# Two-layer transformer with sparse and latent attention and routed experts

A Trainium2 kernel in raw Bass, and a series of changes to it. Each change is traced through the code, then its result is given.

The kernel runs two transformer layers over 256 tokens, with attention first and then one shared expert and 64 routed experts. The sync engine streams expert weights into the four slots of `ring`, the GpSimd queue streams the other weights into `mring`, and the tensor engine puts its small work items alternately into two `work` banks. The routed experts run in windows. In each window the vector engine compares `rank` with `con("iota")` to build selection matrices, and the tensor engine gathers tokens, applies an expert and scatters the weighted result into banks 4 to 7. Counting semaphores such as `y_full`, `y_copied`, `work_full` and `work_free` order the engines, and `link` makes the vector engine wait for its own previous result.

## The inputs

The reference program's inputs, by name, type and shape:

~~~text
x: float32 [1, 256, 1024]
l0_w_in: float32 [1024, 1720]
l0_nsa_pe_k: float32 [32, 64]
l0_nsa_pe_v: float32 [32, 64]
l0_nsa_cmp_k1: float32 [2048, 128]
l0_nsa_cmp_k2: float32 [128, 64]
l0_nsa_cmp_v1: float32 [2048, 128]
l0_nsa_cmp_v2: float32 [128, 64]
l0_mla_q_norm: float32 [256]
l0_mla_w_uq: float32 [256, 768]
l0_mla_kv_norm: float32 [128]
l0_mla_w_ukv: float32 [128, 1024]
l0_w_out: float32 [1024, 1024]
l0_ln1_g: float32 [1024]
l0_ln1_b: float32 [1024]
l0_router: float32 [1024, 64]
l0_router_bias: float32 [64]
l0_exp_gate: float32 [64, 1024, 256]
l0_exp_up: float32 [64, 1024, 256]
l0_exp_down: float32 [64, 256, 1024]
l0_sh_gate: float32 [1024, 256]
l0_sh_up: float32 [1024, 256]
l0_sh_down: float32 [256, 1024]
l0_ln2_g: float32 [1024]
l0_ln2_b: float32 [1024]
l1_w_qkv: float32 [1024, 3072]
l1_w_out: float32 [1024, 1024]
l1_ln1_g: float32 [1024]
l1_ln1_b: float32 [1024]
l1_router: float32 [1024, 64]
l1_router_bias: float32 [64]
l1_exp_gate: float32 [64, 1024, 256]
l1_exp_up: float32 [64, 1024, 256]
l1_exp_down: float32 [64, 256, 1024]
l1_sh_gate: float32 [1024, 256]
l1_sh_up: float32 [1024, 256]
l1_sh_down: float32 [256, 1024]
l1_ln2_g: float32 [1024]
l1_ln2_b: float32 [1024]
~~~

## The kernel

This version passes the check below. Parts that the changes do not touch are left out, as marked.

~~~python
from contextlib import ExitStack
import numpy as np
import concourse.bass as bass
from concourse import mybir
F32 = mybir.dt.float32
BF16 = mybir.dt.bfloat16
I32 = mybir.dt.int32
ALU = mybir.AluOpType
ACT = mybir.ActivationFunctionType
AX = mybir.AxisListType
P = 128
T = 256
NT = T // P
D = 1024
KD = D // P
HD = 64
G, R = 2, 4
CMP_LEN, CMP_STRIDE = 32, 16
N_CMP = (T - CMP_LEN) // CMP_STRIDE + 1
NC = 16
QR, KVR, NOPE, ROPE_D = 256, 128, 64, 32
QK = NOPE + ROPE_D
W_IN = 1720
E_N, FF, TOPG = 64, 256, 4
CAP = 64
RING = 4
SLOT = 2 * KD * FF + (FF // P) * D
CH = KD * 512
MR = 3
ALPHA = 4.0 ** 0.25
LN_EPS, RMS_EPS = 1e-5, 1e-6
NEG = -1e30
HIDE = -3e38
C_Q, C_KC, C_VC, C_KS, C_VS, C_KW, C_VW, C_GATE, C_CQ, C_CKV, C_KR = (
    0, 512, 640, 768, 896, 1024, 1152, 1280, 1304, 1560, 1688)
IN_CHUNKS = [(0, 512), (512, 512), (1024, 512), (1536, W_IN - 1536)]
CONST = {}
# ... lines 38 to 42 left out
N_CONST = _at
N_MASK = 256 + NT * 128
def work_items(layer):
    quad = [(a, b) for a in range(NT) for b in range(2)]
    w = [("xT",) + q for q in quad]
    if layer == 0:
        w += [("proj", c, t) for c in range(4) for t in range(NT)]
        w += [("qT",) + q for q in quad] + [("kT", 0), ("kT", 1), ("kcvc",), ("hid", 0), ("hid", 1), ("cq",), ("ckv",),
                                            ("kcmp",), ("kcmpT",)]
        w += [("uq",) + q for q in quad] + [("ukv",) + q for q in quad]
        w += [("mqT",) + q for q in quad] + [("mkT",) + q for q in quad]
    else:
        for half in range(2):
            w += [("proj", half * 3 + c, t) for c in range(3) for t in range(NT)]
            w += [("qT", half) + q for q in quad] + [("kT", half) + q for q in quad]
    w += [("mixT",) + q for q in quad] + [("out",) + q for q in quad]
    w += [("yT",) + q for q in quad] + [("router",), ("rank",)]
    return w
WORK = {}
for _l in range(2):
    for _n in work_items(_l):
        WORK[(_l,) + _n] = len(WORK)
LAST_USE = [(0, "proj", c, 1) for c in range(4)] + [(0, "hid", 1), (0, "ukv", 1, 1), (0, "out", 0, 1), (0, "out", 1, 1),
                                                     (0, "router")]
LAST_USE += [(1, "proj", c, 1) for c in range(6)] + [(1, "out", 0, 1), (1, "out", 1, 1), (1, "router")]
GROUP = [(0, (0, 1, 2, 3)), (1, (0, 1)), (1, (2, 3)), (0, (4, 5, 6, 7)), (1, (4, 5)), (1, (6, 7))]
UNITS = {}
_u = 0
for _g in ("sel", "win", "cmp", "mla", "h0", "h1"):
    UNITS[_g] = _u
    _u += NT if _g == "cmp" else len(GROUP)
def build(nc, A, table, masks, peT, out):
    ctx = ExitStack()
    with ctx:
        def sb(name, shape, dt=F32):
            return ctx.enter_context(nc.sbuf_tensor(name, shape, dt))
        def sem(name):
            return ctx.enter_context(nc.semaphore(name))
        bank = [ctx.enter_context(nc.psum_tensor(f"bank{i}", [P, 512], F32)) for i in range(8)]
# ... lines 82 to 110 left out
        def view(at, n):
            return scratch[:, at:at + n]
# ... lines 113 to 122 left out
        def kv_pairs(t):
            return proj[:, t, C_KC:C_KC + 256].rearrange("p (g a d) -> p a g d", g=G, a=2)
# ... lines 125 to 148 left out
        def rt(i):
            return rout[:, i * 128:(i + 1) * 128]
# ... lines 151 to 160 left out
        def con(name):
            a, w = CONST[name]
            return cst[:, a:a + w]
# ... lines 164 to 166 left out
        def wg(s):
            return ring[:, s, 0:KD * FF].rearrange("p (k f) -> p k f", k=KD)
        def wu(s):
            return ring[:, s, KD * FF:2 * KD * FF].rearrange("p (k f) -> p k f", k=KD)
        def wd(s):
            return ring[:, s, 2 * KD * FF:SLOT].rearrange("p (j d) -> p j d", j=FF // P)
# ... lines 173 to 195 left out
        picked_ready = sem("picked_ready")
        dve_chain = sem("dve_chain")
        act_chain = sem("act_chain")
        sh_gu = sem("sh_gu")
        sh_silu = sem("sh_silu")
        sh_h = sem("sh_h")
        out_done = sem("out_done")
        L = [dict((n, sem(f"{n}_{l}")) for n in (
            "slot0", "slot1", "slot2", "slot3", "shared_done", "sel_ready", "xg_full", "xg_copied", "selT_full",
            "selT_copied", "gu_full", "silu_done", "h_ready", "y_full", "y_copied", "window_done", "sel_chain"))
             for l in range(2)]
        def value(stage):
            n = WORK[stage]
            return n % 2, n // 2
        block = ctx.enter_context(nc.Block())
        p_names = ("l0_", "l1_")
        ROPED = {}
        for i, n in enumerate(("q", "k", "kv_lat", "blocks", "cmpk", "vbd", "mlaq", "mlak", "q0", "k0", "q1", "k1")):
            ROPED[n] = i + 1
        @block.sync
        def _(sp):
            sp.dma_start(x[:, :, :], A["x"][0].rearrange("(t p) d -> p t d", p=P)).then_inc(const_in, 16)
            sp.dma_start(cst[:, :], table).then_inc(const_in, 16)
            sp.dma_start(scratch[:, 0:N_MASK], masks).then_inc(const_in, 16)
            sp.dma_start(pe_sb[:, :], peT).then_inc(const_in, 16)
            windows = 0
            for l in range(2):
                S, pre = L[l], p_names[l]
                slot = [S[f"slot{i}"] for i in range(RING)]
                def load(s, g_src, u_src, d_src):
                    sp.dma_start(wg(s), g_src.rearrange("(p k) f -> p k f", k=KD)).then_inc(slot[s], 16)
                    sp.dma_start(wu(s), u_src.rearrange("(p k) f -> p k f", k=KD)).then_inc(slot[s], 16)
                    sp.dma_start(wd(s), d_src.rearrange("(j p) d -> p j d", p=P)).then_inc(slot[s], 16)
                def load_expert(s, e):
                    if isinstance(e, int):
                        load(s, A[pre + "exp_gate"][e], A[pre + "exp_up"][e], A[pre + "exp_down"][e])
                    else:
                        load(s, *(A[pre + n][bass.ds(e, 1)].rearrange("a k f -> (a k) f")
                                  for n in ("exp_gate", "exp_up", "exp_down")))
                if l == 0:
                    sp.wait_ge(chunk_in[2], 16)
                else:
                    sp.wait_ge(L[0]["window_done"], windows)
                load(0, A[pre + "sh_gate"], A[pre + "sh_up"], A[pre + "sh_down"])
                load_expert(1, 0)
                for h in range(2):
                    b, v = value((l, "mixT", 1, h))
                    sp.wait_ge(work_free[b], v + 1)
                load_expert(2, 1)
                load_expert(3, 2)
                sp.wait_ge(routed, l + 1)
                windows = sp.value_load(nwin_i[0:1, 0:1], min_val=1, max_val=4)
                sp.wait_ge(S["shared_done"], 1)
                with sp.Fori(0, windows) as w:
                    with sp.Fori(0, 15) as i:
                        for j in range(4):
                            sp.wait_ge(S["y_full"], w * (2 * E_N) + i * 8 + 2 * j)
                            load_expert(j, i * 4 + (j + 3))
                    sp.wait_ge(S["y_full"], w * (2 * E_N) + 2 * 60)
                    load_expert(0, E_N - 1)
                    with sp.If(w + 1 < windows):
                        for j in range(3):
                            sp.wait_ge(S["y_full"], w * (2 * E_N) + 2 * (61 + j))
                            load_expert(j + 1, j)
            sp.wait_ge(x_ready, 4 * NT)
            sp.dma_start(out[0].rearrange("(t p) d -> p t d", p=P), x[:, :, :]).then_inc(out_done, 16)
            sp.wait_ge(out_done, 16)
        @block.gpsimd
        def _(pool):
            c = 0
            def next_chunk():
                nonlocal c
                if c >= MR:
                    b, v = value(LAST_USE[c - MR])
                    pool.wait_ge(work_full[b], v + 1)
                c += 1
                return (c - 1) % MR
            def columns(src, a, w):
                s = next_chunk()
                pool.dma_start(mring[:, s, 0:KD * w].rearrange("p (k n) -> p k n", k=KD),
                               src[:, a:a + w].rearrange("(p k) n -> p k n", k=KD)).then_inc(chunk_in[s], 16)
            def norm_params(l, which, n):
                if n:
                    pool.wait_ge(ln_used, n)
                for i, k in enumerate("gb"):
                    pool.dma_start(lnp[:, i, :], A[f"l{l}_ln{which}_{k}"].partition_broadcast(P)).then_inc(ln_in, 16)
            for l in range(2):
                pre = p_names[l]
                if l == 0:
                    for a, w in IN_CHUNKS:
                        columns(A[pre + "w_in"], a, w)
                    norm_params(0, 1, 0)
                    s = next_chunk()
                    for i, k in enumerate(("cmp_k1", "cmp_v1")):
                        pool.dma_start(mring[64 * i:64 * i + 64, s, :].rearrange("p (l n) -> p l n", n=P),
                                       A[pre + "nsa_" + k].rearrange("(l d) n -> d l n", d=HD)).then_inc(chunk_in[s], 16)
                    s = next_chunk()
                    m = mring[:, s, :]
                    pool.dma_start(m[:, 0:1536].rearrange("p (k n) -> p k n", k=2),
                                   A[pre + "mla_w_uq"].rearrange("(p k) n -> p k n", k=2)).then_inc(chunk_in[s], 16)
                    pool.dma_start(m[:, 1536:2560], A[pre + "mla_w_ukv"]).then_inc(chunk_in[s], 16)
                    pool.dma_start(m[:, 2560:2624], A[pre + "nsa_cmp_k2"]).then_inc(chunk_in[s], 16)
                    pool.dma_start(m[:, 2624:2688], A[pre + "nsa_cmp_v2"]).then_inc(chunk_in[s], 16)
                    pool.dma_start(m[:, 2688:2944], A[pre + "mla_q_norm"].partition_broadcast(P)).then_inc(chunk_in[s], 16)
                    pool.dma_start(m[:, 2944:3072], A[pre + "mla_kv_norm"].partition_broadcast(P)).then_inc(chunk_in[s], 16)
                else:
                    for n in range(6):
                        if n == 2:
                            pool.wait_ge(routed, 1)
                        columns(A[pre + "w_qkv"], (n % 3) * D + (n // 3) * 512, 512)
                    norm_params(1, 1, 2)
                for n in range(2):
                    columns(A[pre + "w_out"], n * 512, 512)
                s = next_chunk()
                pool.dma_start(mring[:, s, 0:512].rearrange("p (k n) -> p k n", k=KD),
                               A[pre + "router"].rearrange("(p k) n -> p k n", k=KD)).then_inc(chunk_in[s], 16)
                pool.dma_start(mring[:, s, 512:576], A[pre + "router_bias"].partition_broadcast(P)).then_inc(chunk_in[s], 16)
                norm_params(l, 2, 2 * l + 1)
        CHUNKS = [16] * 4 + [32, 96, 16, 16, 32] + [16] * 8 + [32]
        chunk_value = [sum(CHUNKS[i] for i in range(n % MR, n + 1, MR)) for n in range(len(CHUNKS))]
        def chunk_landed(eng, n):
            eng.wait_ge(chunk_in[n % MR], chunk_value[n])
            return mring[:, n % MR, :]
        @block.tensor
        def _(pe):
            mm = pe.matmul
            def open_work(stage):
                b, v = value(stage)
                if v:
                    pe.wait_ge(work_free[b], v)
                return work[b]
            def close_work(ins, stage):
                ins.then_inc(work_full[value(stage)[0]], 1)
            def copied(stage):
                b, v = value(stage)
                pe.wait_ge(work_free[b], v + 1)
            def transposed(l, name, src):
                for t in range(NT):
                    for kh in range(2):
                        w = open_work((l, name, t, kh))
                        for i in range(4):
                            ins = pe.transpose(w[:, i * P:(i + 1) * P], src[:, t, 4 * kh + i::KD], ident)
                        close_work(ins, (l, name, t, kh))
            def head_transposes(stages, src, width, needs=None):
                for t in range(NT):
                    for half in range(2):
                        w = open_work(stages + (t, half))
                        for i in range(4):
                            ins = pe.transpose(w[0:width, i * P:(i + 1) * P], src(t, 4 * half + i), ident)
                        close_work(ins, stages + (t, half))
# ... lines 346 to 361 left out
            def unit_scores(u, qt, heads, q, k):
                nk = (qt + 1) * P
                mask = maskb[:, 128 - 128 * qt:256] if qt else maskb[:, 128:256]
                reps = len(heads)
                scores(u, mask.unsqueeze(1).broadcast_to([P, reps, nk]),
                       [(i * nk, (i + 1) * nk, q(h, qt), k(h, nk)) for i, h in enumerate(heads)])
            def unit_transposes(u, n):
                pe.wait_ge(s_exp, u + 1)
                if u >= 2:
                    pe.wait_ge(s_ptcopy, u - 1)
                for i in range(n):
                    ins = pe.transpose(pt_bank[u % 2][:, i * P:(i + 1) * P], p_sb[:, u % 2, i * P:(i + 1) * P], ident)
                ins.then_inc(s_pt, 1)
            def unit_values(u, qt, heads, v):
                pe.wait_ge(s_ptcopy, u + 1)
                for i, h in enumerate(heads):
# ... lines 378 to 382 left out
            def attention(name, ocopies, q, k, v):
                u0 = UNITS[name]
                for n in range(len(GROUP) + 2):
                    if n < len(GROUP):
                        unit_scores(u0 + n, *GROUP[n], q, k)
                    if 1 <= n <= len(GROUP):
                        unit_transposes(u0 + n - 1, 4)
                    if n >= 2:
                        if n == 2 and ocopies:
                            pe.wait_ge(s_ocopy, ocopies)
                        unit_values(u0 + n - 2, *GROUP[n - 2], v)
            pe.wait_ge(const_in, 64)
            for l in range(2):
                S = L[l]
# ... lines 397 to 402 left out
                if l == 0:
# ... lines 404 to 427 left out
                    pe.wait_ge(masks_cast, 1)
                    def q_nsa(h, qt):
                        return qT[0:HD, h, qt * P:(qt + 1) * P]
                    attention("sel", 0, q_nsa, lambda h, nk: kTn[:, 0, h // R, 0:nk],
                              lambda h, kb: proj[:, kb, C_VS + h // R * HD:C_VS + (h // R + 1) * HD])
                    m = chunk_landed(pe, 4)
                    pe.wait_ge(roped, ROPED["blocks"])
                    for kind in range(2):
                        w = open_work((0, "hid", kind))
                        for i in range(CMP_LEN):
                            a = 64 * kind
                            ins = mm(w[:, 0:32], m[a:a + 64, i * P:(i + 1) * P],
                                     blocks[a:a + 64, i].rearrange("p g c -> p (g c)"),
                                     start=(i == 0), stop=(i == CMP_LEN - 1))
                        close_work(ins, (0, "hid", kind))
                    pe.wait_ge(roped, ROPED["kv_lat"])
                    w = open_work((0, "cq"))
                    for k in range(2):
                        for t in range(NT):
                            ins = pe.transpose(w[:, k * T + t * P:k * T + (t + 1) * P], cqn[:, t, k::2], ident)
                    close_work(ins, (0, "cq"))
# ... lines 449 to 488 left out
                    pe.wait_ge(roped, ROPED["vbd"])
                    pe.wait_ge(s_ocopy, 2 * NT)
                    for qt in range(NT):
                        pe.wait_ge(s_ptcopy, u0 + qt + 1)
                        mm(o_bank[qt][:, :], pt_sb[:, (u0 + qt) % 2, 0:P], vbd.rearrange("p h d -> p (h d)"),
                           start=True, stop=True).then_inc(s_pv, 1)
                    pe.wait_ge(roped, ROPED["mlaq"])
                    head_transposes((0, "mqT"), lambda t, h: mlaq[:, t, h, :], QK)
# ... lines 497 to 507 left out
                else:
# ... lines 509 to 524 left out
                    ocopies = 6 * NT
                pe.wait_ge(s_ocopy, ocopies)
                transposed(l, "mixT", mix)
                for t in range(NT):
# ... lines 529 to 543 left out
                close_work(ins, (l, "router"))
                pe.wait_ge(S["slot0"], 48)
                for b, mat in enumerate((wg(0), wu(0))):
                    for j in range(2):
# ... lines 548 to 560 left out
                for j in range(2):
                    for t in range(NT):
                        for n in range(2):
                            ins = mm(bank[4 + 2 * t + n][:, :], h_sh[:, j, t * P:(t + 1) * P],
                                     wd(0)[:, j, n * 512:(n + 1) * 512], start=(j == 0), stop=False,
                                     skip_group_check=True)
                ins.then_inc(S["shared_done"], 1)
                pe.wait_ge(routed, l + 1)
                copied((l, "rank"))
                windows = pe.value_load(nwin_i[0:1, 0:1], min_val=1, max_val=4)
                def gather(at, b):
                    pe.wait_ge(S["sel_ready"], at + 1)
                    for k in range(KD):
                        for t in range(NT):
                            ins = mm(bank[0][:, k * CAP:(k + 1) * CAP], x[:, t, k::KD], sel[:, b, t, :],
                                     start=(t == 0), stop=(t == NT - 1))
                    ins.then_inc(S["xg_full"], 1)
                def await_xg(at):
                    pe.wait_ge(S["xg_copied"], at + 1)
                    mm(bank[0][:, T:T + CAP], ident, ident[:, 0:CAP], start=True, stop=True)
                def turn_sel(at, b):
                    for t in range(NT):
                        ins = pe.transpose(bank[0][0:CAP, t * P:(t + 1) * P], selg[:, b, t, :], ident)
                    ins.then_inc(S["selT_full"], 1)
                def gate_up(at, s, slot_value):
                    pe.wait_ge(S["xg_copied"], at + 1)
                    pe.wait_ge(S[f"slot{s}"], slot_value)
                    for i, mat in enumerate((wg(s), wu(s))):
# ... lines 589 to 594 left out
                def down(at, s):
                    pe.wait_ge(S["h_ready"], at + 1)
                    for n in range(2):
                        for j in range(2):
                            ins = mm(s_bank[n][0:CAP, :], h_sb[:, j, :], wd(s)[:, j, n * 512:(n + 1) * 512],
                                     start=(j == 0), stop=(j == 1))
                        ins.then_inc(S["y_full"], 1)
                def scatter(at, b, gathered=None):
                    pe.wait_ge(S["y_copied"], at * 2 + 2)
                    pe.wait_ge(S["selT_copied"], at + 1)
                    for t in range(NT):
                        for n in range(2):
                            if gathered is not None and t == n == 1:
                                pe.wait_ge(S["xg_copied"], gathered + 1)
                            ins = mm(bank[4 + 2 * t + n][:, :], selT[:, b, t, :], y_sb[:, n * 512:(n + 1) * 512],
                                     start=False, stop=False, skip_group_check=True)
                    return ins
                def expert(w, i, j, first=False, last=False):
                    at = w * E_N + i * 4 + j
                    gate_up(at, (j + 1) % RING, w * (48 * E_N // RING) + i * 48 + 48 * (1 + (j == 3)))
                    s = (j + 1) % RING
                    if not last:
                        pe.wait_ge(S["selT_copied"], at + 1)
                        gather(at + 1, (j + 1) % 2)
                    if not first:
                        scatter(at - 1, (j - 1) % 2, None if last else at + 1)
                    else:
                        await_xg(at + 1)
                    if not last:
                        turn_sel(at + 1, (j + 1) % 2)
                    down(at, s)
                with pe.Fori(0, windows) as w:
# ... lines 627 to 635 left out
                    for j in range(4):
                        expert(w, 15, j, last=(j == 3))
                    scatter(base + (E_N - 1), 1).then_inc(S["window_done"], 1)
        @block.scalar
        def _(act):
            cp = ACT.Copy
            def full(stage):
                b, v = value(stage)
                act.wait_ge(work_full[b], v + 1)
                return work[b]
            def free(ins, stage):
                ins.then_inc(work_free[value(stage)[0]], 1)
            def take(stage, dst, src=lambda w: w[:, :], scale=1.0):
                free(act.activation(dst, src(full(stage)), cp, scale=scale), stage)
# ... lines 650 to 666 left out
            def wait_groups(n):
                act.wait_ge(s_ocopy, n)
            def roots(n, count):
                act.wait_ge(var_ready, n)
                act.activation(std[:, 0:count], var[:, 0:count], ACT.Sqrt).then_inc(act_std, 1)
            n_var = 0
            for l in range(2):
                S = L[l]
                for kh in range(2):
                    take((l, "xT", 0, kh), xT[:, 4 * kh:4 * kh + 4, 0:P], lambda w: w[:, :].rearrange("p (k n) -> p k n", k=4))
                if l == 0:
# ... lines 678 to 698 left out
                    act.wait_ge(act_hid, 1)
                    act.activation(hz, hy, ACT.Exp, scale=-2.0 * (2.0 / np.pi) ** 0.5).then_inc(act_gate, 1)
                    take((0, "cq"), mix[:, :, 512:768], lambda w: w[:, :].rearrange("p (k n) -> p k n", k=2))
                    take((0, "ckv"), mix[:, 0, 768:1024], lambda w: w[:, 0:T])
# ... lines 703 to 750 left out
                def take_xg(at):
                    act.wait_ge(S["xg_full"], at + 1)
                    act.activation(xg, bank[0][:, :].rearrange("p (k c) -> p k c", k=KD), cp).then_inc(S["xg_copied"], 1)
                def take_selT(at, b):
                    act.wait_ge(S["selT_full"], at + 1)
                    act.activation(selT[:, b, :, :], bank[0][0:CAP, 0:T].rearrange("p (t n) -> p t n", t=NT), cp)\
                       .then_inc(S["selT_copied"], 1)
                def silu(at):
                    act.wait_ge(S["gu_full"], at + 1)
                    act.activation(sil, bank[1][:, 0:2 * CAP], ACT.Silu).then_inc(S["silu_done"], 1)
                def take_y(at):
                    act.wait_ge(S["y_full"], at * 2 + 2)
                    act.activation(y_sb[:, 512:1024], s_bank[1][0:CAP, :], cp).then_inc(S["y_copied"], 1)
                def expert(base, i, j, last=False):
                    at = base + i * 4 + j
                    silu(at)
                    if not last:
                        take_xg(at + 1)
                        take_selT(at + 1, (j + 1) % 2)
                    take_y(at)
# ... lines 771 to 779 left out
                for t in range(NT):
                    n_var += 1
                    roots(n_var, 1)
        @block.vector
        def _(dve):
            chain = 0
            n_std = n_ln = n_o = 0
            tt, ts, stt = dve.tensor_tensor, dve.tensor_scalar, dve.scalar_tensor_tensor
            def link(ins):
                nonlocal chain
                chain += 1
                ins.then_inc(dve_chain, 1)
                dve.wait_ge(dve_chain, chain)
            def full(stage):
                b, v = value(stage)
                dve.wait_ge(work_full[b], v + 1)
                return work[b]
            def copied(stage):
                b, v = value(stage)
                dve.wait_ge(work_free[b], v + 1)
            def free(ins, stage):
                ins.then_inc(work_free[value(stage)[0]], 1)
            def take(stage, dst, src=lambda w: w[:, :], scale=None):
                s = src(full(stage))
                free(dve.tensor_copy(dst, s) if scale is None else ts(dst, s, scale, None, ALU.mult), stage)
            def rope(dst, src, tab, nh, d):
# ... lines 806 to 809 left out
                def bc(v, n):
                    return v.unsqueeze(1).broadcast_to([np_, nh, n])
# ... lines 812 to 814 left out
                return tt(dst, a, b, ALU.add)
            def heads(v, nh):
                return v.rearrange("p (h n) -> p h n", h=nh)
            def unit_max(name, n):
                u = UNITS[name] + n
                dve.wait_ge(s_scores, u + 1)
                qt, hs = GROUP[n]
                dve.tensor_reduce(negmax[:, u % 2, 0:len(hs)], heads(s_bank[u % 2][:, :], len(hs)), AX.X, ALU.max,
                                  negate=True).then_inc(s_max, 1)
            def unit_turn(u, w=512):
                dve.wait_ge(s_pt, u + 1)
                if u >= 2:
                    dve.wait_ge(s_pv, u - 1)
                dve.tensor_copy(pt_sb[:, u % 2, 0:w], pt_bank[u % 2][:, 0:w]).then_inc(s_ptcopy, 1)
            def attention(name, finish):
                u0 = UNITS[name]
                for n in range(len(GROUP) + 1):
                    if n < len(GROUP):
                        unit_max(name, n)
                    if n:
                        unit_turn(u0 + n - 1)
                dve.wait_ge(s_exp, u0 + 6)
                link(dve.reciprocal(wgt[:, :, :], rsum[:, :, :]))
                finish(u0 + 6)
            def take_o(upto, col, gate, first):
                nonlocal n_o
                if gate is not None:
                    link(tt(wgt[:, :, :], wgt[:, :, :], gates[:, :, gate * 8:gate * 8 + 8], ALU.mult))
                dve.wait_ge(s_pv, upto)
                for t in range(NT):
                    o = heads(o_bank[t][:, :], 8)
                    w = wgt[:, t, :].unsqueeze(2).broadcast_to([P, 8, HD])
                    m = heads(mix[:, t, col:col + 512], 8)
                    if first:
                        tt(m, o, w, ALU.mult).then_inc(s_ocopy, 1)
                    else:
                        a = heads(tmp[:, t, :], 8)
                        link(tt(a, o, w, ALU.mult))
                        tt(m, m, a, ALU.add).then_inc(s_ocopy, 1)
                n_o += NT
                dve.wait_ge(s_ocopy, n_o)
            def residual(t, n, src):
                xs = x[:, t, n * 512:(n + 1) * 512]
                return stt(xs, xs, ALPHA, src, ALU.mult, ALU.add)
            def layer_norm():
                nonlocal n_std, n_ln
                for t in range(NT):
# ... lines 862 to 865 left out
                    if n_std + t:
                        dve.wait_ge(act_std, n_std + t)
                    ts(var[:, 0:1], mv[:, t, 1:2], LN_EPS, None, ALU.add).then_inc(var_ready, 1)
                    dve.wait_ge(act_std, n_std + t + 1)
                    link(dve.reciprocal(rstd[:, 0:1], std[:, 0:1]))
                    link(ts(x[:, t, :], x[:, t, :], mv[:, t, 0:1], rstd[:, 0:1], ALU.subtract, ALU.mult))
                    if t == 0:
                        dve.wait_ge(ln_in, 32 * (n_ln + 1))
                    link(tt(x[:, t, :], x[:, t, :], lnp[:, 0, :], ALU.mult))
                    ins = tt(x[:, t, :], x[:, t, :], lnp[:, 1, :], ALU.add)
                    ins.then_inc(x_ready, 1)
                dve.wait_ge(x_ready, (n_ln + 1) * NT)
                dve.engine_nop().then_inc(ln_used, 1)
                n_std += NT
                n_ln += 1
# ... lines 881 to 883 left out
            for l in range(2):
                S = L[l]
                for kh in range(2):
                    take((l, "xT", 1, kh), xT[:, 4 * kh:4 * kh + 4, P:T], lambda w: w[:, :].rearrange("p (k n) -> p k n", k=4))
                if l == 0:
# ... lines 889 to 892 left out
                    for t in range(NT):
                        ins = rope(heads(qr[:, t, :], 8), heads(proj[:, t, C_Q:C_Q + 512], 8), rope64[:, t], 8, HD)
                        link(ins)
                    dve.engine_nop().then_inc(roped, 1)
                    dve.tensor_copy(kv_pairs(1), full((0, "proj", 1, 1))[:, 0:256].rearrange("p (a g d) -> p a g d", a=2, g=G))
                    take((0, "proj", 1, 1), proj[:, 1, C_KS:C_KW], lambda b: b[:, 256:512])
# ... lines 899 to 903 left out
                    for t in range(NT):
                        for i, a in enumerate((C_KS, C_KW)):
                            link(rope(heads(kr0[:, t, i * P:(i + 1) * P], 2), heads(proj[:, t, a:a + P], 2), rope64[:, t], 2, HD))
                    dve.engine_nop().then_inc(roped, 1)
                    for t in range(NT):
                        for i, (a, w) in enumerate(((C_CQ, QR), (C_CKV, KVR))):
                            link(dve.tensor_tensor_reduce(tmp[:, 0, 0:w], proj[:, t, a:a + w], proj[:, t, a:a + w], 1.0 / w,
                                                          RMS_EPS, ALU.mult, ALU.add, var[:, 2 * t + i:2 * t + i + 1]))
                    dve.engine_nop().then_inc(var_ready, 1)
                    dve.wait_ge(act_std, 1)
                    n_std = 1
                    link(dve.reciprocal(rstd[:, :], std[:, :]))
                    m5 = chunk_landed(dve, 5)
                    for t in range(NT):
                        for i, (a, w, g, dst) in enumerate(((C_CQ, QR, 2688, cqn), (C_CKV, KVR, 2944, ckvn))):
                            link(stt(dst[:, t, :], proj[:, t, a:a + w], rstd[:, 2 * t + i:2 * t + i + 1],
                                     m5[:, g:g + w], ALU.mult, ALU.mult))
                    dve.engine_nop().then_inc(roped, 1)
                    dve.wait_ge(act_gate, 1)
                    link(ts(gates[:, :, :], gates[:, :, :], 1.0, None, ALU.add))
# ... lines 924 to 930 left out
                    for g in range(G):
                        for hl in range(2):
                            a = kcvcT[:, g, hl * 16:hl * 16 + N_CMP * 16].rearrange("p (c l) -> p l c", l=16)
                            ins = tt(blocks[:, hl * 16:hl * 16 + 16, g, 0:N_CMP], a,
                                     pe_sb[:, hl * 16:hl * 16 + 16].unsqueeze(2).broadcast_to([P, 16, N_CMP]), ALU.add)
                            link(ins)
                    dve.engine_nop().then_inc(roped, 1)
                    def finish_first(col, gate, first):
                        return lambda upto: take_o(upto, col, gate, first)
                    attention("sel", finish_first(0, 1, True))
                    for kind in range(2):
                        take((0, "hid", kind), hx[:, 32 * kind:32 * kind + 32], lambda w: w[:, 0:32])
                    for kind in range(2):
                        copied((0, "hid", kind))
                    link(tt(hy, hx, hx, ALU.mult))
                    link(ts(hy, hy, 0.044715, 1.0, ALU.mult, ALU.add))
                    link(tt(hy, hy, hx, ALU.mult))
                    dve.engine_nop().then_inc(act_hid, 1)
                    dve.wait_ge(act_gate, 2)
                    link(ts(hz, hz, 1.0, None, ALU.add))
# ... lines 951 to 953 left out
                    link(dve.tensor_copy(tmp[:, 0, 0:128].rearrange("p (g r c) -> p g r c", g=G, r=R),
                                    hk[:, 32:64].rearrange("p (g c) -> p g c", g=G).unsqueeze(2).broadcast_to([P, G, R, NC])))
                    dve.engine_nop().then_inc(hid_in, 1)
                    w = full((0, "kcmp"))
                    dve.tensor_copy(kc, w[0:32, 0:64])
                    free(dve.tensor_copy(vrep, w[:, 64:128]), (0, "kcmp"))
                    copied((0, "kcmp"))
                    link(rope(kcr.unsqueeze(1), kc.unsqueeze(1), ropec, 1, HD))
                    dve.engine_nop().then_inc(roped, 1)
                    link(tt(vbd, vrep.unsqueeze(1).broadcast_to([P, 8, HD]),
                            con("diag").unsqueeze(2).broadcast_to([P, 8, HD]), ALU.mult))
                    dve.engine_nop().then_inc(roped, 1)
                    take((0, "kcmpT"), kcmpT, lambda w: w[0:64, 0:32])
                    for half in range(2):
                        take((0, "uq", 1, half), mlaq[:, 1, 4 * half:4 * half + 4, :],
                             lambda w: w[:, 0:384].rearrange("p (h n) -> p h n", h=4), scale=QK ** -0.5)
                    for half in range(2):
                        take((0, "ukv", 1, half), ukv[:, 1, half * 512:(half + 1) * 512])
                    u0 = UNITS["cmp"]
                    for qt in range(NT):
                        dve.wait_ge(s_scores, u0 + qt + 1)
                        s = heads(s_bank[(u0 + qt) % 2][:, 0:P], 8)
                        link(dve.tensor_reduce(negmax[:, qt, 0:8], s, AX.X, ALU.max, negate=True))
                        tt(heads(tmp[:, 1, qt * P:(qt + 1) * P], 8), s, negmax[:, qt, 0:8].unsqueeze(2).broadcast_to([P, 8, NC]),
                           ALU.add).then_inc(s_max, 1)
                    for qt in range(NT):
                        dve.wait_ge(s_exp, u0 + qt + 1)
                        link(dve.tensor_reduce(rsum[:, qt, :], heads(p_sb[:, (u0 + qt) % 2, 0:P], 8), AX.X, ALU.add))
                    for qt in range(NT):
                        unit_turn(u0 + qt, P)
# ... lines 984 to 990 left out
                    for t in range(NT):
                        q = mlaq[:, t, :, NOPE:QK]
                        link(rope(q, q, rope32[:, t], 8, ROPE_D))
                    dve.engine_nop().then_inc(roped, 1)
                    for t in range(NT):
                        kv = heads(ukv[:, t, :], 8)
                        dve.tensor_copy(kfull[:, t, :, 0:NOPE], kv[:, :, 0:NOPE])
                        link(rope(heads(krope[:, t, :], 1), heads(proj[:, t, C_KR:C_KR + ROPE_D], 1), rope32[:, t], 1, ROPE_D))
                        link(dve.tensor_copy(kfull[:, t, :, NOPE:QK],
                                             krope[:, t, :].unsqueeze(1).broadcast_to([P, 8, ROPE_D])))
                    dve.engine_nop().then_inc(roped, 1)
                    for h in range(2):
                        take((0, "mqT", 1, h), qT[0:QK, 4 * h:4 * h + 4, P:T],
# ... lines 1004 to 1008 left out
                else:
                    for half in range(2):
                        if half:
                            pass
                        for c in range(2):
# ... lines 1014 to 1016 left out
                            for t in range(NT):
                                dst = (qr, kr)[c]
                                link(rope(heads(dst[:, t, :], 8), heads(proj1[:, t, c * 512:(c + 1) * 512], 8), rope64[:, t], 8, HD))
                            dve.engine_nop().then_inc(roped, 1)
                        take((1, "proj", 3 * half + 2, 1), vmoba[:, half, 1, :])
                        for h in range(2):
# ... lines 1023 to 1072 left out
                link(ts(picked, replaced, HIDE, None, ALU.is_equal))
                dve.engine_nop().then_inc(picked_ready, 1)
                link(tt(gate_w, score, picked, ALU.mult))
                link(dve.tensor_reduce(wsum[:, 0:2], gate_w, AX.X, ALU.add))
# ... lines 1077 to 1079 left out
                dve.wait_ge(sh_silu, l + 1)
                tt(h_sh.rearrange("p j t -> p (j t)"), s_bank[1][:, :], sil_sh, ALU.mult).then_inc(sh_h, 1)
                w = full((l, "rank"))
                r2 = w[:, 0:128].rearrange("p (t e) -> p t e", t=NT)
                link(stt(rank, r2, 1000.0, picked, ALU.add, ALU.mult))
                link(ts(rank, rank, -1000.0, None, ALU.add))
                link(dve.tensor_reduce(nwin_f[:, 0:1], w[:, 128:192], AX.X, ALU.max))
                link(ts(nwin_f[:, 1:2], nwin_f[:, 0:1], float(CAP), 1.0, ALU.is_gt, ALU.add))
                link(stt(nwin_f[:, 2:3], nwin_f[:, 0:1], 2.0 * CAP, nwin_f[:, 1:2], ALU.is_gt, ALU.add))
                ins = stt(nwin_i[:, :], nwin_f[:, 0:1], 3.0 * CAP, nwin_f[:, 2:3], ALU.is_gt, ALU.add)
                free(ins, (l, "rank"))
                copied((l, "rank"))
                dve.engine_nop().then_inc(routed, 1)
                windows = dve.value_load(nwin_i[0:1, 0:1], min_val=1, max_val=4)
                def make_sel(at, e, b):
                    for t in range(NT):
# ... lines 1096 to 1098 left out
                        ins = ts(selg[:, b, t, :], con("iota"), pick[0], pick[1], ALU.is_equal, ALU.mult)
                    ins.then_inc(S["sel_ready"], 1)
                def multiply(at):
                    dve.wait_ge(S["silu_done"], at + 1)
                    tt(h_sb.rearrange("p j c -> p (j c)"), bank[1][:, 2 * CAP:4 * CAP], sil, ALU.mult).then_inc(S["h_ready"], 1)
                def take_y(at):
                    dve.wait_ge(S["y_full"], at * 2 + 1)
                    dve.tensor_copy(y_sb[:, 0:512], s_bank[0][0:CAP, :]).then_inc(S["y_copied"], 1)
                def expert(base, i, j, ahead=True):
                    at = base + i * 4 + j
                    multiply(at)
                    if ahead:
                        dve.wait_ge(S["selT_full"], at + 1)
                        make_sel(at + 2, i * 4 + (j + 2), j % 2)
                    take_y(at)
                with dve.Fori(0, windows) as w:
# ... lines 1115 to 1117 left out
                    with dve.Fori(0, 15) as i:
                        for j in range(4):
                            expert(base, i, j)
                    for j in range(4):
                        expert(base, 15, j, ahead=(j < 2))
                    dve.wait_ge(S["selT_full"], base + E_N)
                    ts(rank, rank, -float(CAP), None, ALU.add).then_inc(S["sel_chain"], 1)
                    dve.wait_ge(S["sel_chain"], w + 1)
                dve.wait_ge(S["window_done"], windows)
                for t in range(NT):
                    for n in range(2):
                        ins = residual(t, n, bank[4 + 2 * t + n][:, :])
                link(ins)
                layer_norm()
_INS = ["x"] + ["l0_" + n for n in (
# ... lines 1133 to 1136 left out
def rope_table(pos, d):
    half = d // 2
    inv = (np.float32(10000.0) ** (-np.arange(half, dtype=np.float32) / np.float32(half))).astype(np.float32)
    ang = (pos.astype(np.float32)[:, None] * inv[None, :]).astype(np.float64)
    c, s = np.cos(ang), np.sin(ang)
    return np.stack([np.concatenate([c, c], -1), np.concatenate([-s, s], -1)], 1).astype(np.float32)
def constants():
    p = np.arange(P)
    f = {"ident": np.eye(P), "before": (p[:, None] < p[None, :]), "ones": np.ones((P, P)),
         "iota": np.tile(np.arange(CAP), (P, 1)),
         "lower": np.tile((np.arange(8)[None, :] < np.arange(8)[:, None]).reshape(1, 64), (P, 1)),
         "diag": (p[:, None] // NC == np.arange(8)[None, :]),
         "valid": (p[:, None] + P * np.arange(NT)[None, :] >= CMP_LEN - 1)}
    for d in (64, 32):
        f[f"rope{d}"] = np.concatenate([rope_table(t * P + p, d).reshape(P, 2 * d) for t in range(NT)], 1)
    ends = np.tile(np.arange(NC) * CMP_STRIDE + CMP_LEN - 1, G)
    f["ropec"] = np.concatenate([rope_table(ends, 64).reshape(32, 128), np.zeros((P - 32, 128))], 0)
    tab = np.zeros((P, N_CONST), np.float32)
    for n, (a, w) in CONST.items():
        tab[:, a:a + w] = f[n]
    mask = np.zeros((P, N_MASK), np.float32)
    mask[:, 128:256] = np.where(p[None, :] > p[:, None], NEG, 0.0)
    c = p % NC
    for qt in range(NT):
        seen = (c[None, :] * CMP_STRIDE + CMP_LEN - 1 <= qt * P + p[:, None]) & (c[None, :] < N_CMP)
        mask[:, 256 + qt * P:256 + (qt + 1) * P] = np.where(seen, 0.0, NEG)
    return tab, mask
def kernel(**inputs):
# ... lines 1165 to 1169 left out
    def declare(name, a):
        a = np.ascontiguousarray(a)
        arrays[f"in_{name}_dram"] = a
        return nc.dram_tensor(f"in_{name}_dram", a.shape, _mybir.dt.from_np(a.dtype), kind="ExternalInput").ap()
# ... lines 1174 to 1178 left out
    out = nc.dram_tensor("out_0_dram", (1, T, D), _mybir.dt.from_np(np.dtype("float32")), kind="ExternalOutput").ap()
# ... lines 1180 to 1183 left out
~~~

## The check

Each version is built for the chip and then run in the instruction-level simulator with its race detector on. The run must end, and the outputs must be finite and agree with the reference within bounds. A version can fail by a data race (a PSUM bank conflict among them), a semaphore race, a deadlock, NaN or inf, wrong values, a read of memory that it has not written, or a refusal by the build. The simulator fills memory that was never written with NaN and refuses most reads of bytes that still belong to an earlier tile.

## Change 1, to the kernel above

~~~diff
--- before.py
+++ after.py
@@ -199,9 +199,10 @@
         sh_gu = sem("sh_gu")
         sh_silu = sem("sh_silu")
         sh_h = sem("sh_h")
+        experts_done = sem("experts_done")
         out_done = sem("out_done")
         L = [dict((n, sem(f"{n}_{l}")) for n in (
-            "slot0", "slot1", "slot2", "slot3", "shared_done", "sel_ready", "xg_full", "xg_copied", "selT_full",
+            "slot0", "slot1", "slot2", "slot3", "sel_ready", "xg_full", "xg_copied", "selT_full",
             "selT_copied", "gu_full", "silu_done", "h_ready", "y_full", "y_copied", "window_done", "sel_chain"))
              for l in range(2)]
         def value(stage):
@@ -235,7 +236,7 @@
                 if l == 0:
                     sp.wait_ge(chunk_in[2], 16)
                 else:
-                    sp.wait_ge(L[0]["window_done"], windows)
+                    sp.wait_ge(experts_done, 1)
                 load(0, A[pre + "sh_gate"], A[pre + "sh_up"], A[pre + "sh_down"])
                 load_expert(1, 0)
                 for h in range(2):
@@ -245,17 +246,16 @@
                 load_expert(3, 2)
                 sp.wait_ge(routed, l + 1)
                 windows = sp.value_load(nwin_i[0:1, 0:1], min_val=1, max_val=4)
-                sp.wait_ge(S["shared_done"], 1)
                 with sp.Fori(0, windows) as w:
                     with sp.Fori(0, 15) as i:
                         for j in range(4):
-                            sp.wait_ge(S["y_full"], w * (2 * E_N) + i * 8 + 2 * j)
+                            sp.wait_ge(S["y_full"], w * (2 * E_N) + i * 8 + (2 * j + 2))
                             load_expert(j, i * 4 + (j + 3))
-                    sp.wait_ge(S["y_full"], w * (2 * E_N) + 2 * 60)
+                    sp.wait_ge(S["y_full"], w * (2 * E_N) + 2 * 61)
                     load_expert(0, E_N - 1)
                     with sp.If(w + 1 < windows):
                         for j in range(3):
-                            sp.wait_ge(S["y_full"], w * (2 * E_N) + 2 * (61 + j))
+                            sp.wait_ge(S["y_full"], w * (2 * E_N) + 2 * (62 + j))
                             load_expert(j + 1, j)
             sp.wait_ge(x_ready, 4 * NT)
             sp.dma_start(out[0].rearrange("(t p) d -> p t d", p=P), x[:, :, :]).then_inc(out_done, 16)
@@ -564,7 +564,8 @@
                             ins = mm(bank[4 + 2 * t + n][:, :], h_sh[:, j, t * P:(t + 1) * P],
                                      wd(0)[:, j, n * 512:(n + 1) * 512], start=(j == 0), stop=False,
                                      skip_group_check=True)
-                ins.then_inc(S["shared_done"], 1)
+                            if j == t == 1:
+                                ins.then_inc(S["y_full"], 1)
                 pe.wait_ge(routed, l + 1)
                 copied((l, "rank"))
                 windows = pe.value_load(nwin_i[0:1, 0:1], min_val=1, max_val=4)
@@ -759,7 +760,7 @@
                     act.wait_ge(S["gu_full"], at + 1)
                     act.activation(sil, bank[1][:, 0:2 * CAP], ACT.Silu).then_inc(S["silu_done"], 1)
                 def take_y(at):
-                    act.wait_ge(S["y_full"], at * 2 + 2)
+                    act.wait_ge(S["y_full"], at * 2 + 4)
                     act.activation(y_sb[:, 512:1024], s_bank[1][0:CAP, :], cp).then_inc(S["y_copied"], 1)
                 def expert(base, i, j, last=False):
                     at = base + i * 4 + j
@@ -1084,9 +1085,9 @@
                 link(stt(rank, r2, 1000.0, picked, ALU.add, ALU.mult))
                 link(ts(rank, rank, -1000.0, None, ALU.add))
                 link(dve.tensor_reduce(nwin_f[:, 0:1], w[:, 128:192], AX.X, ALU.max))
-                link(ts(nwin_f[:, 1:2], nwin_f[:, 0:1], float(CAP), 1.0, ALU.is_gt, ALU.add))
-                link(stt(nwin_f[:, 2:3], nwin_f[:, 0:1], 2.0 * CAP, nwin_f[:, 1:2], ALU.is_gt, ALU.add))
-                ins = stt(nwin_i[:, :], nwin_f[:, 0:1], 3.0 * CAP, nwin_f[:, 2:3], ALU.is_gt, ALU.add)
+                link(ts(nwin_f[:, 1:2], nwin_f[:, 0:1], 32.0, 1.0, ALU.is_gt, ALU.add))
+                link(stt(nwin_f[:, 2:3], nwin_f[:, 0:1], 64.0, nwin_f[:, 1:2], ALU.is_gt, ALU.add))
+                ins = stt(nwin_i[:, :], nwin_f[:, 0:1], 96.0, nwin_f[:, 2:3], ALU.is_gt, ALU.add)
                 free(ins, (l, "rank"))
                 copied((l, "rank"))
                 dve.engine_nop().then_inc(routed, 1)
@@ -1102,7 +1103,7 @@
                     dve.wait_ge(S["silu_done"], at + 1)
                     tt(h_sb.rearrange("p j c -> p (j c)"), bank[1][:, 2 * CAP:4 * CAP], sil, ALU.mult).then_inc(S["h_ready"], 1)
                 def take_y(at):
-                    dve.wait_ge(S["y_full"], at * 2 + 1)
+                    dve.wait_ge(S["y_full"], at * 2 + 3)
                     dve.tensor_copy(y_sb[:, 0:512], s_bank[0][0:CAP, :]).then_inc(S["y_copied"], 1)
                 def expert(base, i, j, ahead=True):
                     at = base + i * 4 + j
@@ -1121,9 +1122,10 @@
                     for j in range(4):
                         expert(base, 15, j, ahead=(j < 2))
                     dve.wait_ge(S["selT_full"], base + E_N)
-                    ts(rank, rank, -float(CAP), None, ALU.add).then_inc(S["sel_chain"], 1)
+                    ts(rank, rank, -32.0, None, ALU.add).then_inc(S["sel_chain"], 1)
                     dve.wait_ge(S["sel_chain"], w + 1)
-                dve.wait_ge(S["window_done"], windows)
+                    dve.wait_ge(S["window_done"], w + 1)
+                dve.engine_nop().then_inc(experts_done, 1)
                 for t in range(NT):
                     for n in range(2):
                         ins = residual(t, n, bank[4 + 2 * t + n][:, :])
~~~

The change folds `shared_done` into two `y_full` increments with shifted waits, replaces the sync engine's `window_done` wait by `experts_done`, moves the vector engine's `window_done` wait into the loop, and steps windows by 32. Two things are to be checked: whether each picked token's `rank` matches `con("iota")` in exactly one window, and whether every `y_full` threshold counts the shared expert's two increments.

`rank` keeps a picked token's place among its expert's tokens, and `ts(rank, rank, -32.0, None, ALU.add)` lowers it by 32 after each window. `con("iota")` still comes from `np.tile(np.arange(CAP), (P, 1))`, the values 0 to 63, and `selg` is set where `ALU.is_equal` holds, times `pick[1]`. A token of rank 40 equals column 40 in window 0. Its expert has more than 32 tokens, so `nwin_i` is at least 2, and in window 1 the same token equals column 8. Every rank r from 32 to 127 is matched in window r // 32 and also in the window before it.

The shared expert adds 2 to `y_full`, for `n` = 0 and 1 under `if j == t == 1:`. The waits `at * 2 + 3`, `at * 2 + 4`, `(2 * j + 2)`, `2 * 61` and `2 * (62 + j)` count those 2, so the engines stay in step.

`scatter` accumulates into banks 4 to 7 with `start=False`. A token of rank 32 to 127 therefore gets its expert's weighted output twice, and `residual` carries the doubled term into `x`.

Verdict: it gives wrong values.

Result: the version gave wrong values.

~~~text
output 0 (1, 256, 1024): relative error 9.124e-02 (under 2e-2 is asked for); farthest at (0, 237, 659): -13.068316459655762 for -44.87162780761719
~~~

## Change 2, to the kernel above

~~~diff
--- before.py
+++ after.py
@@ -199,9 +199,10 @@
         sh_gu = sem("sh_gu")
         sh_silu = sem("sh_silu")
         sh_h = sem("sh_h")
+        experts_done = sem("experts_done")
         out_done = sem("out_done")
         L = [dict((n, sem(f"{n}_{l}")) for n in (
-            "slot0", "slot1", "slot2", "slot3", "shared_done", "sel_ready", "xg_full", "xg_copied", "selT_full",
+            "slot0", "slot1", "slot2", "slot3", "sel_ready", "xg_full", "xg_copied", "selT_full",
             "selT_copied", "gu_full", "silu_done", "h_ready", "y_full", "y_copied", "window_done", "sel_chain"))
              for l in range(2)]
         def value(stage):
@@ -245,17 +246,16 @@
                 load_expert(3, 2)
                 sp.wait_ge(routed, l + 1)
                 windows = sp.value_load(nwin_i[0:1, 0:1], min_val=1, max_val=4)
-                sp.wait_ge(S["shared_done"], 1)
                 with sp.Fori(0, windows) as w:
                     with sp.Fori(0, 15) as i:
                         for j in range(4):
-                            sp.wait_ge(S["y_full"], w * (2 * E_N) + i * 8 + 2 * j)
+                            sp.wait_ge(S["y_full"], w * (2 * E_N) + i * 8 + (2 * j + 2))
                             load_expert(j, i * 4 + (j + 3))
-                    sp.wait_ge(S["y_full"], w * (2 * E_N) + 2 * 60)
+                    sp.wait_ge(S["y_full"], w * (2 * E_N) + 2 * 61)
                     load_expert(0, E_N - 1)
                     with sp.If(w + 1 < windows):
                         for j in range(3):
-                            sp.wait_ge(S["y_full"], w * (2 * E_N) + 2 * (61 + j))
+                            sp.wait_ge(S["y_full"], w * (2 * E_N) + 2 * (62 + j))
                             load_expert(j + 1, j)
             sp.wait_ge(x_ready, 4 * NT)
             sp.dma_start(out[0].rearrange("(t p) d -> p t d", p=P), x[:, :, :]).then_inc(out_done, 16)
@@ -564,7 +564,8 @@
                             ins = mm(bank[4 + 2 * t + n][:, :], h_sh[:, j, t * P:(t + 1) * P],
                                      wd(0)[:, j, n * 512:(n + 1) * 512], start=(j == 0), stop=False,
                                      skip_group_check=True)
-                ins.then_inc(S["shared_done"], 1)
+                            if j == t == 1:
+                                ins.then_inc(S["y_full"], 1)
                 pe.wait_ge(routed, l + 1)
                 copied((l, "rank"))
                 windows = pe.value_load(nwin_i[0:1, 0:1], min_val=1, max_val=4)
@@ -759,7 +760,7 @@
                     act.wait_ge(S["gu_full"], at + 1)
                     act.activation(sil, bank[1][:, 0:2 * CAP], ACT.Silu).then_inc(S["silu_done"], 1)
                 def take_y(at):
-                    act.wait_ge(S["y_full"], at * 2 + 2)
+                    act.wait_ge(S["y_full"], at * 2 + 4)
                     act.activation(y_sb[:, 512:1024], s_bank[1][0:CAP, :], cp).then_inc(S["y_copied"], 1)
                 def expert(base, i, j, last=False):
                     at = base + i * 4 + j
@@ -1102,7 +1103,7 @@
                     dve.wait_ge(S["silu_done"], at + 1)
                     tt(h_sb.rearrange("p j c -> p (j c)"), bank[1][:, 2 * CAP:4 * CAP], sil, ALU.mult).then_inc(S["h_ready"], 1)
                 def take_y(at):
-                    dve.wait_ge(S["y_full"], at * 2 + 1)
+                    dve.wait_ge(S["y_full"], at * 2 + 3)
                     dve.tensor_copy(y_sb[:, 0:512], s_bank[0][0:CAP, :]).then_inc(S["y_copied"], 1)
                 def expert(base, i, j, ahead=True):
                     at = base + i * 4 + j
~~~

The change drops `shared_done`, lets the shared expert's last two matmuls each increment `y_full`, raises the waits on `y_full` to match, and declares `experts_done`. Two things are to be checked: whether each sync-engine `y_full` threshold is reached only after the last read of the slot that `load_expert` overwrites, and whether both `take_y` functions wait for their own expert's `down` increment.

`if j == t == 1:` holds for the shared expert's last two matmuls, so `y_full` is 2 once `wd(0)` has been read. Each `down` adds 2, which makes 2 + 2k after k experts. The Trainium skill, page "TensorE: Matmul & The Clock Gate", states that matmuls complete in program order, so this count covers all earlier slot reads. Expert e sits in slot (e + 1) % 4. `load_expert(j, i * 4 + (j + 3))` replaces expert 4i + j - 1 and waits for k = 4i + j; at i = j = 0 the value 2 is the shared expert's own. `2 * 61` means k = 60, with expert 59 gone from slot 0. `2 * (62 + j)` means k = 61 + j, with expert 60 + j gone from slot j + 1. Each window adds 128 to counts and thresholds alike.

`down` for expert `at` raises `y_full` to 2·at + 3 after `s_bank[0]` and to 2·at + 4 after `s_bank[1]`. The vector engine waits for `at * 2 + 3` and copies `s_bank[0]`; the scalar engine waits for `at * 2 + 4` and copies `s_bank[1]`. Each reads its own expert's finished half.

Verdict: it passes the check.

Result: the version passed the check.

## Change 3, to the kernel above

~~~diff
--- before.py
+++ after.py
@@ -47,7 +47,7 @@
     w = [("xT",) + q for q in quad]
     if layer == 0:
         w += [("proj", c, t) for c in range(4) for t in range(NT)]
-        w += [("qT",) + q for q in quad] + [("kT", 0), ("kT", 1), ("kcvc",), ("hid", 0), ("hid", 1), ("cq",), ("ckv",),
+        w += [("qT",) + q for q in quad] + [("kT", 0), ("kT", 1), ("kcvc",), ("hid",), ("cq",), ("ckv",),
                                             ("kcmp",), ("kcmpT",)]
         w += [("uq",) + q for q in quad] + [("ukv",) + q for q in quad]
         w += [("mqT",) + q for q in quad] + [("mkT",) + q for q in quad]
@@ -62,7 +62,7 @@
 for _l in range(2):
     for _n in work_items(_l):
         WORK[(_l,) + _n] = len(WORK)
-LAST_USE = [(0, "proj", c, 1) for c in range(4)] + [(0, "hid", 1), (0, "ukv", 1, 1), (0, "out", 0, 1), (0, "out", 1, 1),
+LAST_USE = [(0, "proj", c, 1) for c in range(4)] + [(0, "hid"), (0, "ukv", 1, 1), (0, "out", 0, 1), (0, "out", 1, 1),
                                                      (0, "router")]
 LAST_USE += [(1, "proj", c, 1) for c in range(6)] + [(1, "out", 0, 1), (1, "out", 1, 1), (1, "router")]
 GROUP = [(0, (0, 1, 2, 3)), (1, (0, 1)), (1, (2, 3)), (0, (4, 5, 6, 7)), (1, (4, 5)), (1, (6, 7))]
@@ -431,15 +431,15 @@
                     attention("sel", 0, q_nsa, lambda h, nk: kTn[:, 0, h // R, 0:nk],
                               lambda h, kb: proj[:, kb, C_VS + h // R * HD:C_VS + (h // R + 1) * HD])
                     m = chunk_landed(pe, 4)
+                    w = open_work((0, "hid"))
                     pe.wait_ge(roped, ROPED["blocks"])
                     for kind in range(2):
-                        w = open_work((0, "hid", kind))
                         for i in range(CMP_LEN):
                             a = 64 * kind
-                            ins = mm(w[:, 0:32], m[a:a + 64, i * P:(i + 1) * P],
+                            ins = mm(w[:, 32 * kind:32 * kind + 32], m[a:a + 64, i * P:(i + 1) * P],
                                      blocks[a:a + 64, i].rearrange("p g c -> p (g c)"),
                                      start=(i == 0), stop=(i == CMP_LEN - 1))
-                        close_work(ins, (0, "hid", kind))
+                    close_work(ins, (0, "hid"))
                     pe.wait_ge(roped, ROPED["kv_lat"])
                     w = open_work((0, "cq"))
                     for k in range(2):
@@ -783,7 +783,6 @@
         @block.vector
         def _(dve):
             chain = 0
-            n_std = n_ln = n_o = 0
             tt, ts, stt = dve.tensor_tensor, dve.tensor_scalar, dve.scalar_tensor_tensor
             def link(ins):
                 nonlocal chain
@@ -837,7 +836,6 @@
                 link(dve.reciprocal(wgt[:, :, :], rsum[:, :, :]))
                 finish(u0 + 6)
             def take_o(upto, col, gate, first):
-                nonlocal n_o
                 if gate is not None:
                     link(tt(wgt[:, :, :], wgt[:, :, :], gates[:, :, gate * 8:gate * 8 + 8], ALU.mult))
                 dve.wait_ge(s_pv, upto)
@@ -848,11 +846,11 @@
                     if first:
                         tt(m, o, w, ALU.mult).then_inc(s_ocopy, 1)
                     else:
-                        a = heads(tmp[:, t, :], 8)
+                        a = heads(tmp[:, 0, :], 8)
                         link(tt(a, o, w, ALU.mult))
                         tt(m, m, a, ALU.add).then_inc(s_ocopy, 1)
-                n_o += NT
-                dve.wait_ge(s_ocopy, n_o)
+            n_std = 0
+            n_ln = 0
             def residual(t, n, src):
                 xs = x[:, t, n * 512:(n + 1) * 512]
                 return stt(xs, xs, ALPHA, src, ALU.mult, ALU.add)
@@ -938,10 +936,10 @@
                     def finish_first(col, gate, first):
                         return lambda upto: take_o(upto, col, gate, first)
                     attention("sel", finish_first(0, 1, True))
-                    for kind in range(2):
-                        take((0, "hid", kind), hx[:, 32 * kind:32 * kind + 32], lambda w: w[:, 0:32])
-                    for kind in range(2):
-                        copied((0, "hid", kind))
+                    w = full((0, "hid"))
+                    ins = dve.tensor_copy(hx, w[:, 0:64])
+                    free(ins, (0, "hid"))
+                    copied((0, "hid"))
                     link(tt(hy, hx, hx, ALU.mult))
                     link(ts(hy, hy, 0.044715, 1.0, ALU.mult, ALU.add))
                     link(tt(hy, hy, hx, ALU.mult))
@@ -973,8 +971,8 @@
                     for qt in range(NT):
                         dve.wait_ge(s_scores, u0 + qt + 1)
                         s = heads(s_bank[(u0 + qt) % 2][:, 0:P], 8)
-                        link(dve.tensor_reduce(negmax[:, qt, 0:8], s, AX.X, ALU.max, negate=True))
-                        tt(heads(tmp[:, 1, qt * P:(qt + 1) * P], 8), s, negmax[:, qt, 0:8].unsqueeze(2).broadcast_to([P, 8, NC]),
+                        link(dve.tensor_reduce(negmax[:, 0, 0:8], s, AX.X, ALU.max, negate=True))
+                        tt(heads(tmp[:, 1, qt * P:(qt + 1) * P], 8), s, negmax[:, 0, 0:8].unsqueeze(2).broadcast_to([P, 8, NC]),
                            ALU.add).then_inc(s_max, 1)
                     for qt in range(NT):
                         dve.wait_ge(s_exp, u0 + qt + 1)
~~~

The change merges the two `hid` work items into one bank, drops `take_o`'s closing `s_ocopy` wait, and uses one slice each of `tmp` and `negmax` for both token tiles. Two things are to be checked: whether the remaining vector-engine waits order every reuse of `tmp[:, 0, :]`, `negmax[:, 0, 0:8]`, `wgt` and `mix`, and whether the first `hid` sum survives the second group's `start`.

`attention("sel", finish_first(0, 1, True))` takes the `first` branch of `take_o`: `wgt` is written under `link`, then `mix` is written, and `tmp` is untouched. The new rewrite of `negmax[:, 0, 0:8]`, and every later use of `finish_first`, stand behind `w = full((0, "hid"))` in the vector program. The vector engine gets there only after the tensor engine has closed `hid`, so this place is not what decides.

For `hid`, kind 0 runs 32 matmuls with operands on partitions 0 to 63 into columns 0 to 31, and kind 1 runs 32 on partitions 64 to 127 into columns 32 to 63. Both now use the one bank from `open_work((0, "hid"))`, over all 128 output partitions. Kind 1's `start` clears status bits, not data, and kind 0 adds nothing afterwards, so that flag is harmless.

The operands lie in different row tiles, however, which the array runs concurrently, and no wait stands between kind 0's last matmul and kind 1's first. The Trainium skill, page "PSUM — Partial Sum Buffer", lists writes from two row tiles of one tiling mode into one bank and quadrant, with nothing to order them, as a collision, so disjoint columns are no protection here. The two groups race on that bank.

Verdict: it fails with a data race.

Result: the version failed with a data race.

~~~text
PsumBankConflict: PSUM bank conflict (core 0): PE WRITE(bank1) and the earlier PE WRITE(bank1) both use PSUM bank 1, partitions 0-31, and nothing orders them: the earlier instruction is PE instruction #210 and engine PE is only synchronized with PE instructions through #170. PSUM collision: two Tensor Engine matmuls from different row tiles (stationary operands at SBUF partitions 0 and 64, tiling mode 64x128) write the same PSUM bank quadrant (partitions 0-127 and 0-127) without ordering. The PE array runs different row tiles of one tiling mode concurrently; on trn2 this is NRT error 1004 (PSUM_COLLISION) at 4 or more fp32 columns per matmul and silently wrong sums at 1-2 columns. Order the two with a semaphore wait, or put them on different banks. (neuron-cc's scheduler fences such pairs, in a pass concourse does not run; Tile serializes the accesses to each PSUM bank.)
[cut]
~~~
